# A change to a kernel

A Trainium2 kernel in raw Bass. Each change is traced through the code before it is run; then its result is given, and at the end why.

## The inputs

From the reference program:

~~~python
D_MODEL = 1024
BATCH = 1
SEQ = 1024
DEPTH = 1
DEC_BATCH = 1
DEC_SEQ = 64
PAST_LEN = 128
CHUNK = 64
D_CONV = D_MODEL
CONV_W = 31
D_GMLP = D_MODEL
GMLP_CHUNK = 128
GMLP_GROUPS = 8
GMLP_GW = D_GMLP // GMLP_GROUPS
N_HEADS = 8
HEAD_DIM = 128
N_KV = 2
GQA_G = N_HEADS // N_KV
IDX_HEADS = 8
IDX_DIM = 64
TOPK_MAX = 256
Q_BLOCK = 128
D_FF = 4 * D_MODEL
N_BRANCH = 3
EPS = 1e-6
IN_SPLIT = (2 * D_CONV, 2 * D_GMLP, N_HEADS * HEAD_DIM, N_KV * HEAD_DIM, N_KV * HEAD_DIM,
            IDX_HEADS * IDX_DIM, IDX_DIM, IDX_HEADS, N_BRANCH * D_MODEL)
IN_COLS = 2 * D_CONV + 2 * D_GMLP + N_HEADS * HEAD_DIM + 2 * N_KV * HEAD_DIM + IDX_HEADS * IDX_DIM + IDX_DIM + IDX_HEADS + N_BRANCH * D_MODEL
kernel_name = 'hybrid_stream_conv_gmlp_dsa_step'
_drawn_inputs = setup_inputs
def setup_inputs(seed: int = 0) -> dict:
    key = jax.random.key(seed)
    ks = iter(jax.random.split(key, 40))
    nrm = lambda shape, scale: scale * jax.random.normal(next(ks), shape, jnp.float32)
    D = D_MODEL
    return {
        'x_prompt': nrm((BATCH, SEQ, D), 1.0),
        'x_sample': nrm((DEC_BATCH, DEC_SEQ, D), 1.0),
        'c_prompt': nrm((BATCH, D), 1.0),
        'c_sample': nrm((DEC_BATCH, D), 1.0),
        'cache_k': nrm((DEPTH, DEC_BATCH, PAST_LEN, N_KV, HEAD_DIM), 1.0),
        'cache_v': nrm((DEPTH, DEC_BATCH, PAST_LEN, N_KV, HEAD_DIM), 1.0),
        'cache_kidx': nrm((DEPTH, DEC_BATCH, PAST_LEN, IDX_DIM), 1.0),
        'cache_conv': nrm((DEPTH, DEC_BATCH, CONV_W - 1, D_CONV), 0.5),
        'w_ada': nrm((DEPTH, D, 6 * D), 0.5 * D ** -0.5),
        'b_ada': nrm((DEPTH, 6 * D), 0.1),
        'g_norm1': 1.0 + nrm((DEPTH, D), 0.05),
        'w_in': nrm((DEPTH, D, IN_COLS), D ** -0.5),
        'w_dw': nrm((DEPTH, CONV_W, D_CONV), CONV_W ** -0.5),
        'b_dw': nrm((DEPTH, D_CONV), 0.02),
        'ln_c_g': 1.0 + nrm((DEPTH, D_CONV), 0.05),
        'ln_c_b': nrm((DEPTH, D_CONV), 0.02),
        'w_pa': nrm((DEPTH, D_CONV, D), D_CONV ** -0.5),
        'ln_v_g': 1.0 + nrm((DEPTH, D_GMLP), 0.05),
        'ln_v_b': nrm((DEPTH, D_GMLP), 0.02),
        'w_s': nrm((DEPTH, GMLP_GROUPS, GMLP_CHUNK, GMLP_CHUNK), GMLP_CHUNK ** -0.5),
        'b_s': 1.0 + nrm((DEPTH, GMLP_GROUPS, GMLP_CHUNK), 0.1),
        'w_pb': nrm((DEPTH, D_GMLP, D), D_GMLP ** -0.5),
        'g_q': 1.0 + nrm((DEPTH, HEAD_DIM), 0.05),
        'g_k': 1.0 + nrm((DEPTH, HEAD_DIM), 0.05),
        'w_pc': nrm((DEPTH, N_HEADS * HEAD_DIM, D), (N_HEADS * HEAD_DIM) ** -0.5),
        'w_o': nrm((DEPTH, D, D), D ** -0.5),
        'g_norm2': 1.0 + nrm((DEPTH, D), 0.05),
        'w_1': nrm((DEPTH, D, D_FF), D ** -0.5),
        'b_1': nrm((DEPTH, D_FF), 0.02),
        'w_2': nrm((DEPTH, D_FF, D), D_FF ** -0.5),
        'b_2': nrm((DEPTH, D), 0.02),
    }
def setup_inputs(seed=0):
    import zlib
    import numpy as np
    out = dict(_drawn_inputs(seed))
    spreads = {}
    factors = {'cache_k': 3.787,
     'cache_v': 2.789,
     'b_dw': 8.0,
     'ln_c_g': 8.0,
     'ln_c_b': 32.914,
     'ln_v_b': 2.909,
     'b_s': 4.396,
     'g_q': 8.0,
     'b_1': 6.128,
     'b_2': 47.329,
     'g_norm2': 3.456}
    for name, (base, spread) in spreads.items():
        noise = np.random.default_rng([zlib.crc32(name.encode()), seed]).standard_normal(out[name].shape)
        drawn = base * np.exp(spread * noise) if base else spread * noise
        out[name] = __import__('jax').numpy.asarray(drawn.astype(out[name].dtype))
    for name, factor in factors.items():
        out[name] = (out[name] * factor).astype(out[name].dtype)
    return out
~~~

## The kernel

This version passes the check below. Parts that the changes do not touch are left out, as marked.

~~~python
from contextlib import ExitStack
import concourse.bass as bass
from concourse import mybir
ALU = mybir.AluOpType
ACT = mybir.ActivationFunctionType
AX_X = mybir.AxisListType.X
F32 = mybir.dt.float32
F32R = mybir.dt.float32r
I32 = mybir.dt.int32
P = 128
D = 1024
KT = D // P
SEQ, DEC, PAST = 1024, 64, 128
TT = SEQ // P
CH = 3
CW = 364
NT = CH * CW
TOK = SEQ + DEC
# ... lines 19 to 23 left out
IH, IDIM = 8, 64
# ... lines 25 to 47 left out
N_U = N_GATE + 3 * KT
N_VG = N_U + KT
N_PC = N_VG + KT
# ... lines 51 to 56 left out
R_GN1, R_BDW, R_LCG, R_LCB, R_LVG, R_LVB, R_GN2, R_B2 = (KT * i for i in range(8))
# ... lines 58 to 60 left out
R_N = R_GK + 1
# ... lines 62 to 77 left out
def wait(eng, sem, value):
    if isinstance(value, int) and value <= 0:
        return
    eng.wait_ge(sem, value)
class Order:
    def __init__(self, eng, sem):
        self.eng, self.sem, self.n = eng, sem, 0
    def mark(self, ins):
        self.n += 1
        ins.then_inc(self.sem, 1)
    def settle(self):
        self.eng.wait_ge(self.sem, self.n)
def hybrid_stream_step(nc, x_prompt, x_sample, c_prompt, c_sample, cache_k, cache_v, cache_kidx, cache_conv,
# ... lines 91 to 93 left out
                       new_k_s, new_v_s, new_ki_s, new_conv_s, new_gv_s):
    with ExitStack() as ctx:
        def sem(name):
            return ctx.enter_context(nc.semaphore(name))
        base = 16640
        at = [base]
        def put(name, shape, dt=F32, offset=None):
            size = 4
            for s in shape[1:]:
                size *= s
            if offset is None:
                offset = at[0]
                at[0] += (size + 31) // 32 * 32
            return nc.alloc_sbuf_tensor_at(name, shape, dt, offset=offset)
        o_xa = at[0]
        xa = put("xa", [P, 2, KT, NT], F32R)
# ... lines 110 to 115 stand in the diff
        score = put("score", [P, SW])
        o_ap = at[0]
        apad = put("apad", [P, KT, APW])
        xT = put("xT", [P, KT, NT], offset=o_ap)
        qiT = put("qiT", [P, IH * IDIM // P, NT], offset=o_ap)
        kiT = put("kiT", [P, NKEY], offset=o_ap + 4 * (IH * IDIM // P) * NT)
        zT = put("zT", [P, KT, NT], offset=o_ap)
        probs1 = put("probs1", [P, G, SEQ], offset=o_ap)
        kT = put("kT", [P, NKV, NKEY])
        vtok = put("vtok", [P, TT + 2, NKV * DH])
        at[0] = max(at[0], o_b + 8 * KT * NT)
# ... lines 127 to 129 left out
        st = put("st", [P, 5, (TT + 1) * P])
        ident = put("ident", [P, P])
        mean_d = put("mean_d", [P, P])
        mean_h = put("mean_h", [P, P])
        o_dist = at[0]
        dist = put("dist", [P, SEQ])
        dist01 = put("dist01", [P, 3 * P])
        wmT = put("wmT", [P, KT, P])
# ... lines 138 to 142 left out
        par = put("par", [P, R_N])
# ... lines 144 to 154 left out
        one = put("one", [P, 1])
# ... lines 156 to 168 left out
        acc = ctx.enter_context(nc.psum_tensor("acc", [P, 2, CH, 512], F32))
        aux = ctx.enter_context(nc.psum_tensor("aux", [P, 2, 512], F32))
        xT_d = nc.dram_tensor("xT_d", [P, KT, NT], F32).ap()
        gate_d = nc.dram_tensor("gate_d", [3 * KT, P, NT], F32).ap()
        u_d = nc.dram_tensor("u_d", [KT, P, NT], F32).ap()
        q_d = nc.dram_tensor("q_d", [H, P, NT], F32).ap()
        ya_d = nc.dram_tensor("ya_d", [KT, P, NT], F32).ap()
        yb_d = nc.dram_tensor("yb_d", [KT, P, NT], F32).ap()
        m_d = nc.dram_tensor("m_d", [KT, P, NT], F32).ap()
        w_load = [sem("w_load0"), sem("w_load1")]
        w_hi, w_split = sem("w_hi"), sem("w_split")
        prod = sem("prod")
        ev_act = sem("ev_act")
        ev_dve = sem("ev_dve")
        o_dve, o_pool = sem("o_dve"), sem("o_pool")
        par_ld, par_tr, par_ok = sem("par_ld"), sem("par_tr"), sem("par_ok")
        ones_ok, iota_ok, dist_ok = sem("ones_ok"), sem("iota_ok"), sem("dist_ok")
        x_ld = [sem(f"x_ld{i}") for i in range(3)]
        x_tr, x_eva, x_evd, xs_d = sem("x_tr"), sem("x_eva"), sem("x_evd"), sem("xs_d")
# ... lines 188 to 194 stand in the diff
        kw_tr, kw_ev, ki_ok = sem("kw_tr"), sem("kw_ev"), sem("ki_ok")
        kc_ld, kc_tr, kc_ev = sem("kc_ld"), sem("kc_tr"), sem("kc_ev")
        cv_ld = sem("cv_ld")
        ws_ld, ws_tr, ws_eva, ws_evd, ws_ok = (sem(n) for n in ("ws_ld", "ws_tr", "ws_eva", "ws_evd", "ws_ok"))
# ... lines 199 to 207 left out
        kv_tr, kv_ev, k_out, q_st, out_dma = sem("kv_tr"), sem("kv_ev"), sem("k_out"), sem("q_st"), sem("out_dma")
        ln_sq, ln_mm, ln_mean, ln_var, ln_rt, ln_ok = (sem(n) for n in (
            "ln_sq", "ln_mm", "ln_mean", "ln_var", "ln_rt", "ln_ok"))
        lnc_c, lnc_n, lnc_s = sem("lnc_c"), sem("lnc_n"), sem("lnc_s")
# ... lines 212 to 218 stand in the diff
        pt_tr, pt_eva, pt_evd, pv_mm = sem("pt_tr"), sem("pt_eva"), sem("pt_evd"), sem("pv_mm")
        o_hi, o_lo = sem("o_hi"), sem("o_lo")
        g_ld, br_ld, m_st = ([sem(f"{n}{j}") for j in range(2)] for n in ("g_ld", "br_ld", "m_st"))
        br_hi, br_lo, mp_ld, m_ok, m_hi, m_lo = (sem(n) for n in ("br_hi", "br_lo", "mp_ld", "m_ok", "m_hi", "m_lo"))
# ... lines 223 to 231 left out
        def stage(i, n=NT, p=P):
            return st[0:p, i, 0:n]
        def chunks(ap):
            return ap.rearrange("p (c n) -> p c n", c=CH)
        def product(s, m=P):
            return acc[0:m, s, :, 0:CW]
# ... lines 238 to 245 left out
        def dist_of(t):
            first = SEQ - P - P * (1 if t == TT else t)
# ... lines 248 to 355 left out
        def _(pool):
            own = Order(pool, o_pool)
            own.mark(nc.gpsimd.memset(ident[:, :], 0.0))
            nc.gpsimd.memset(mean_d[:, :], 1.0 / D).then_inc(ones_ok, 1)
# ... lines 360 to 363 left out
            nc.gpsimd.memset(xT[:, :, TOK:NT], 0.0).then_inc(ones_ok, 1)
# ... lines 365 to 367 left out
            def split_tile(n, count, s, m=P, k=KT):
                pool.wait_ge(w_load[s], 16 * count)
                wait(pool, prod, n - 1)
                part = raw[:, s, 0:k, 0:m]
                nc.gpsimd.tensor_tensor(whi[:, s, 0:k, 0:m], part, one[:, 0:1].unsqueeze(2).broadcast_to([P, k, m]),
                                        ALU.mult).then_inc(w_hi, 1)
                pool.wait_ge(w_hi, n + 1)
                nc.gpsimd.tensor_tensor(wlo[:, s, 0:k, 0:m], part, whi[:, s, 0:k, 0:m].bitcast(F32),
                                        ALU.subtract).then_inc(w_split, 1)
# ... lines 377 to 380 left out
            def lo_parts(x, first):
                for k in range(KT):
                    pool.wait_ge(h_hi, first + k + 1)
                    nc.gpsimd.tensor_tensor(x[:, 1, k, :], stage(1 + 3 * (k % 2)), x[:, 0, k, :].bitcast(F32),
                                            ALU.subtract).then_inc(h_lo, 1)
# ... lines 386 to 389 left out
            nc.gpsimd.affine_select(out=wmT[:, :, :], in_=wmT[:, :, :], compare_op=ALU.is_ge, fill=0.0,
                                    base=0, pattern=[[0, KT], [1, P]], channel_multiplier=-1).then_inc(ws_ok, 1)
            with pool.Fori(0, (N_GLU - 1) // 2) as i:
# ... lines 393 to 396 left out
            with pool.Fori(0, KT) as i:
                for j in range(2):
                    split_pair(N_GLU + 2, i, j)
                pool.wait_ge(ev_act, 2 * i + (N_GLU + 2))
                nc.gpsimd.tensor_tensor(apad[:, bass.ds(i, 1), HIST:HIST + SEQ], st[:, 2:3, 0:SEQ],
                                        st[:, 3:4, 0:SEQ], ALU.mult)
                nc.gpsimd.tensor_tensor(apad[:, bass.ds(i, 1), APW - DEC:APW], st[:, 2:3, SEQ:TOK],
                                        st[:, 3:4, SEQ:TOK], ALU.mult).then_inc(glu_done, 1)
            with pool.Fori(0, (N_VG - N_GATE) // 2) as i:
                for j in range(2):
                    split_pair(N_GATE + 2, i, j)
# ... lines 408 to 415 stand in the diff
                pool.wait_ge(rs_ok, i + 1)
                part = probs(a, h)
                nc.gpsimd.tensor_scalar(part, part, ri[0:part.shape[0], i % H:i % H + 1], None, ALU.mult).then_inc(pr_ok, 1)
            for b, (n0, x) in enumerate(((N_PC + 2, xb), (N_PB + 2, xa))):
                with pool.Fori(0, KT // 2) as i:
                    for j in range(2):
                        pool.wait_ge(br_hi, 2 * i + (KT * b + j + 1))
                        nc.gpsimd.tensor_tensor(x[:, 1, bass.ds(2 * i + j, 1), :], st[:, 2 + j:3 + j, 0:NT],
                                                x[:, 0, bass.ds(2 * i + j, 1), :].bitcast(F32),
                                                ALU.subtract).then_inc(br_lo, 1)
                        split_pair(n0, i, j)
            with pool.Fori(0, KT // 2) as i:
                for j in range(2):
                    pool.wait_ge(m_hi, 2 * i + (j + 1))
                    nc.gpsimd.tensor_tensor(xb[:, 1, bass.ds(2 * i + j, 1), :], st[:, 4:5, 0:NT],
                                            xb[:, 0, bass.ds(2 * i + j, 1), :].bitcast(F32),
                                            ALU.subtract).then_inc(m_lo, 1)
# ... lines 433 to 435 left out
            with pool.Fori(0, KT // 2) as i:
                for j in range(2):
                    pool.wait_ge(sq_ok, 2 * i + (KT + j + 1))
                    pool.wait_ge(sq_add, 2 * i + (j + 1))
                    nc.gpsimd.tensor_tensor(stage(2), stage(2), stage(j), ALU.add).then_inc(sq_add, 1)
                    split_pair(N_WO + 2, i, j)
            lo_parts(xb, KT)
            def hidden_lo(m, j):
                pool.wait_ge(f_hi, m + 1)
                nc.gpsimd.tensor_tensor(xf[:, 1, j, :], stage(2 + j % 2), xf[:, 0, j, :].bitcast(F32),
                                        ALU.subtract).then_inc(f_lo, 1)
# ... lines 447 to 465 left out
        def _(act):
# ... lines 467 to 469 left out
            for t in range(TT + 1):
                act.wait_ge(x_tr, 2 * t + 1)
                r = rows(t)
                nc.scalar.activation(xT[:, 0:4, P * t:P * t + r],
                                     aux[:, 0, 0:4 * r].rearrange("p (k n) -> p k n", k=4), ACT.Copy).then_inc(x_eva, 1)
            def rms_and_hi(src, x, first):
                for k in range(KT):
                    wait(act, sq_mm, first + max(k - 1, 0))
                    nc.scalar.activation(stage(k % 2), src[:, k, :], ACT.Square).then_inc(sq_ok, 1)
                act.wait_ge(sq_mm, first + KT)
                root_and_hi(x, first)
            def root_and_hi(x, first):
                nc.scalar.activation(chunks(stage(2)), product(1), ACT.Sqrt, bias=eps[:, 0:1]).then_inc(rt_ok, 1)
                for k in range(KT):
                    act.wait_ge(h_ok, first + k + 1)
# ... lines 485 to 507 left out
            def qk_tile(n, s, idx):
                act.wait_ge(prod, n + 1)
                wait(act, qk_ok, idx)
                nc.scalar.activation(chunks(stage(0)), product(s), ACT.Copy)
                nc.scalar.activation(chunks(stage(1)), product(s), ACT.Square).then_inc(ev_act, 1)
                for c in range(CH):
                    act.wait_ge(qk_mm, CH * idx + (c + 1))
                    nc.scalar.activation(st[:, 2, CW * c:CW * (c + 1)], aux[:, c % 2, 0:CW], ACT.Sqrt,
                                         bias=eps[:, 0:1]).then_inc(qk_rt, 1)
            for j in range(NKV):
                qk_tile(N_KV + j, (N_KV + j) % 2, j)
                act.wait_ge(kv_ev, CH * (j + 1))
                act.dma_start(new_k_p[0, 0, :, j, :].rearrange("(t p) d -> p t d", p=P),
                              st[:, 4, 0:SEQ].rearrange("p (t d) -> p t d", t=TT)).then_inc(k_out, 16)
                act.dma_start(new_k_s[0, 0, :, j, :], st[0:DEC, 4, SEQ:SEQ + DH]).then_inc(k_out, 16)
            for j in range(NKV):
                n = N_KV + NKV + j
                act.wait_ge(prod, n + 1)
                act.wait_ge(qk_ok, NKV)
                wait(act, kv_tr, CH * (NKV + j) if j else 0)
                nc.scalar.activation(chunks(stage(0)), product(n % 2), ACT.Copy).then_inc(ev_act, 1)
            act.wait_ge(kv_ev, CH * 2 * NKV)
            act.dma_start(new_v_p[0, 0].rearrange("(t p) n d -> p t (n d)", p=P), vtok[:, 0:TT, :]).then_inc(out_dma, 16)
            act.dma_start(new_v_s[0, 0].rearrange("j n d -> j (n d)"), vtok[0:DEC, TT + 1, :]).then_inc(out_dma, 16)
# ... lines 532 to 540 left out
            for i, (t, c, w, h) in enumerate(SCORES):
                act.wait_ge(sc_mm, i + 1)
                wait(act, sc_add, i - 1)
# ... lines 544 to 546 left out
            with act.Fori(0, KT) as i:
                act.wait_ge(prod, 2 * i + (N_GLU + 1))
                act.wait_ge(glu_done, i + 1)
                nc.scalar.activation(chunks(stage(2)), product(N_GLU % 2), ACT.Copy).then_inc(ev_act, 1)
                act.wait_ge(prod, 2 * i + (N_GLU + 2))
                nc.scalar.activation(chunks(stage(3)), product((N_GLU + 1) % 2), ACT.Sigmoid).then_inc(ev_act, 1)
            act.wait_ge(sc_add, NSC)
            def gate_pair(i):
                for j in range(2):
                    act.wait_ge(prod, 2 * i + (N_GATE + 1 + j))
                    wait(act, gate_st[j], 16 * i)
                    nc.scalar.activation(chunks(stage(j)), product((N_GATE + j) % 2), ACT.Sigmoid).then_inc(ev_act, 1)
                    act.wait_ge(ev_act, 2 * i + (N_GATE + 1 + j))
# ... lines 560 to 562 left out
            with act.Fori(1, 3 * KT // 2) as i:
                gate_pair(i)
            with act.Fori(0, KT // 2) as i:
                for j in range(2):
                    act.wait_ge(prod, 2 * i + (N_U + 1 + j))
                    act.wait_ge(gate_st[j], 16 * i + 16 * 3 * KT // 2)
                    nc.scalar.activation(chunks(stage(j)), product((N_U + j) % 2), ACT.Gelu_apprx_tanh).then_inc(ev_act, 1)
                    act.wait_ge(ev_act, 2 * i + (N_U + 1 + j))
                    act.dma_start(u_d[bass.ds(2 * i + j, 1)].rearrange("a p n -> p (a n)"), stage(j)).then_inc(gate_st[j], 16)
            for j in range(2):
                act.wait_ge(gate_st[j], 16 * 4 * KT // 2)
            act.wait_ge(ada_mm, ADA1 + MODS - MOD1)
            act.dma_start(bs_row[:, :, :], b_s[0:1]).then_inc(bs_ld, 16)
            def layer_norm_stats(src, nth):
                first = KT * nth
# ... lines 578 to 584 stand in the diff
                act.wait_ge(ln_var, nth + 1)
                nc.scalar.activation(stage(4), stage(3), ACT.Sqrt, bias=eps[:, 0:1]).then_inc(ln_rt, 1)
            act.wait_ge(conv_ok, KT)
            act.wait_ge(tail_ev, 4)
            act.dma_start(new_conv_p[0, 0], st[0:HIST, 4, 0:D]).then_inc(tl_st, 16)
            act.dma_start(new_conv_s[0, 0], st[0:HIST, 3, 0:D]).then_inc(tl_st, 16)
            layer_norm_stats(apad, 0)
            act.wait_ge(iota_ok, 1)
            nc.scalar.activation(dist[:, :], dist[:, :], ACT.Abs).then_inc(dist_ok, 1)
            def swish_pair(i):
                for j in range(2):
                    act.wait_ge(lnc_n, 2 * i + (j + 1))
                    nc.scalar.activation(stage(j), stage(j), ACT.Silu, bias=par[:, bass.ds(2 * i + (R_LCB + j), 1)],
                                         scale=par[:, bass.ds(2 * i + (R_LCG + j), 1)]).then_inc(lnc_s, 1)
                    act.wait_ge(lnc_s, 2 * i + (j + 1))
# ... lines 600 to 633 stand in the diff
                    act.wait_ge(lg_mm, H * (t - 1))
                act.dma_start((qt, qt2)[t % 2][:, :, 0:rows(t)],
                              q_d[:, :, P * t:P * t + rows(t)].rearrange("h p n -> p h n")).then_inc(q_ld[t % 2], 16)
            load_q(0)
            load_q(1)
            def attended(a):
# ... lines 640 to 642 left out
                nc.scalar.activation(xa[:, 0, G * n:G * n + G, P * t:P * t + r],
                                     acc[:, n, 2, 0:G * r].rearrange("p (h q) -> p h q", h=G), ACT.Copy).then_inc(o_hi, 1)
            for nxt, h, a, blocks in attention_steps():
                for b in blocks:
                    i = FIRST[a] + b
                    if i % 2 == 0:
# ... lines 649 to 651 left out
                        wait(act, pv_mm, i - 1)
                        nc.scalar.activation(st[0:kr, 4, 0:G * r], aux[0:kr, 0, 0:G * r], ACT.Copy).then_inc(pt_eva, 1)
                if h == 0 and a >= 1:
                    attended(a - 1)
                if nxt is not None:
                    i = G * nxt + h
                    act.wait_ge(lg_mx, i + 1)
                    part = probs(nxt, h)
# ... lines 660 to 666 left out
            def branch_pair(b, i):
                for j in range(2):
# ... lines 669 to 672 left out
                    if b == 2:
                        wait(act, m_ok, idx - (KT + 1))
                    act.dma_start(stage(j), gate_d[bass.ds(2 * i + (gate + j), 1)].rearrange("a p n -> p (a n)"))\
                       .then_inc(g_ld[j], 16)
                    if b:
                        wait(act, m_ok, idx - KT)
                        if b == 2:
                            wait(act, m_lo, 2 * i + j)
                        act.dma_start(stage(4), m_d[bass.ds(2 * i + j, 1)].rearrange("a p n -> p (a n)")).then_inc(mp_ld, 16)
                    if b < 2:
                        wait(act, br_lo, idx - 1)
# ... lines 684 to 686 left out
                        nc.scalar.activation((xb, xa)[b][:, 0, bass.ds(2 * i + j, 1), :], st[:, 2 + j:3 + j, 0:NT],
                                             ACT.Copy).then_inc(br_hi, 1)
                        act.wait_ge(m_ok if b else ev_dve, idx + 1 - (KT if b else 0))
                        act.dma_start(m_d[bass.ds(2 * i + j, 1)].rearrange("a p n -> p (a n)"), stage(j)).then_inc(m_st[j], 16)
                    else:
                        act.wait_ge(m_ok, idx + (1 - KT))
                        nc.scalar.activation(xb[:, 0, bass.ds(2 * i + j, 1), :], st[:, 4:5, 0:NT], ACT.Copy).then_inc(m_hi, 1)
            act.wait_ge(o_lo, len(ATT))
            for b in range(3):
                if b == 1:
                    act.wait_ge(prod, N_PB)
                if b == 2:
                    act.wait_ge(prod, N_PA)
# ... lines 700 to 740 left out
        def _(dve):
            own = Order(dve, o_dve)
# ... lines 743 to 806 left out
            def norm_qk(idx, out_pieces, gain):
# ... lines 808 to 810 left out
                for out, a, b in out_pieces:
                    ins = nc.vector.scalar_tensor_tensor(out, st[:, 0, a:b], gain, st[:, 3, a:b], ALU.mult, ALU.mult)
# ... lines 813 to 836 left out
            for i, (t, c, w, h) in enumerate(SCORES):
                dve.wait_ge(sc_relu, i + 1)
                out = score_of(t)[:, c:c + w]
                part = st[0:rows(t), i % 2, 0:w]
# ... lines 841 to 887 left out
            with dve.Fori(0, KT) as i:
                row = apad[:, bass.ds(i, 1), :].rearrange("p a n -> p (a n)")
# ... lines 890 to 897 left out
                for a, b in halves:
                    nc.vector.tensor_scalar(conv[:, a:b], row[:, 1 + a:1 + b], tap[:, 1:2], par[:, bass.ds(i + R_BDW, 1)],
                                            ALU.mult, ALU.add).then_inc(conv_ch, 1)
                for m, w in enumerate(list(range(2, CONV_W)) + [0]):
                    for c, (a, b) in enumerate(halves):
                        dve.wait_ge(conv_ch, 2 * CONV_W * i + (2 * m + c + 1))
                        nc.vector.scalar_tensor_tensor(conv[:, a:b], row[:, w + a:w + b], tap[:, w:w + 1], conv[:, a:b],
                                                       ALU.mult, ALU.add).then_inc(conv_ch, 1)
# ... lines 906 to 908 left out
                nc.vector.tensor_copy(row[:, SEQ:TOK], conv[:, CONV_N - DEC:CONV_N]).then_inc(conv_ok, 1)
# ... lines 910 to 914 left out
            def layer_norm_stats(nth):
                dve.wait_ge(ln_mean, nth + 1)
                step(nc.vector.tensor_tensor(stage(3), stage(2), stage(2), ALU.mult))
                step(nc.vector.scalar_tensor_tensor(chunks(stage(3)), product(1), 1.0, chunks(stage(3)),
                                                    ALU.mult, ALU.subtract))
                nc.vector.tensor_scalar(stage(3), stage(3), 0.0, None, ALU.max).then_inc(ln_var, 1)
                dve.wait_ge(ln_rt, nth + 1)
                nc.vector.reciprocal(stage(3), stage(4)).then_inc(ln_ok, 1)
                dve.wait_ge(ln_ok, nth + 1)
# ... lines 924 to 929 left out
            def centre_pair(i):
                for j in range(2):
                    wait(dve, ya_st[j], 16 * i)
                    nc.vector.tensor_tensor(st[:, j:j + 1, 0:NT], apad[:, bass.ds(2 * i + j, 1), 0:NT], st[:, 2:3, 0:NT],
                                            ALU.subtract).then_inc(lnc_c, 1)
                    dve.wait_ge(lnc_c, 2 * i + (j + 1))
                    nc.vector.tensor_tensor(stage(j), stage(j), stage(3), ALU.mult).then_inc(lnc_n, 1)
# ... lines 937 to 939 left out
            dve.wait_ge(lnc_n, KT)
            dve.wait_ge(dist_ok, 1)
            for u, t in enumerate(STILES):
                r, w = rows(t), WIDTH[t]
                sc, bar = score_of(t), s_cand[0:r, u:u + 1].bitcast(F32)
                tie, rank, more = st[0:r, 2, 0:w], st[0:r, 3, 0:w], s_cnt[0:r, u:u + 1]
                own.mark(nc.vector.tensor_scalar(tie, sc, bar, None, ALU.is_equal))
                step(nc.vector.tensor_scalar(rank, sc, bar, 0.0, ALU.is_gt, ALU.add, accum_out=more))
                own.mark(nc.vector.tensor_scalar(more, more, -1.0, float(TOPK_S if t == TT else TOPK), ALU.mult, ALU.add))
                step(nc.vector.tensor_tensor_scan(rank, tie, tie, 0.0, ALU.add, ALU.max))
                step(nc.vector.scalar_tensor_tensor(tie, rank, more, tie, ALU.is_le, ALU.mult))
                step(nc.vector.scalar_tensor_tensor(tie, sc, bar, tie, ALU.is_gt, ALU.add))
                step(nc.vector.tensor_scalar(tie, tie, 0.5, BIG, ALU.is_lt, ALU.mult))
                step(nc.vector.tensor_tensor(sc, tie, dist_of(t), ALU.add))
            for t in range(2):
                own.mark(nc.vector.tensor_copy(dist01[:, t * P:t * P + WIDTH[t]], dist_of(t)))
            own.settle()
            for t in range(2):
                own.mark(nc.vector.memset(dist01[0:CHUNK, t * P + WIDTH[t] - CHUNK:t * P + WIDTH[t]], BIG))
# ... lines 959 to 992 stand in the diff
                dve.wait_ge(pr_exp, i + 1)
                nc.vector.reciprocal(ri[0:r, i % H:i % H + 1], rs[0:r, i % H:i % H + 1]).then_inc(rs_ok, 1)
            def attended(a):
# ... lines 996 to 998 left out
                cols = xa[:, :, G * n:G * n + G, P * t:P * t + r]
                nc.vector.tensor_tensor(cols[:, 1], acc[:, n, 2, 0:G * r].rearrange("p (h q) -> p h q", h=G),
                                        cols[:, 0].bitcast(F32), ALU.subtract).then_inc(o_lo, 1)
            for nxt, h, a, blocks in attention_steps():
                if nxt is not None:
                    i = G * nxt + h
                    t, n = ATT[nxt]
                    part = probs(nxt, h)
# ... lines 1007 to 1010 left out
                    nc.vector.scalar_tensor_tensor(part, bias_of(t), -float(2.0 ** (-8.0 * (i % H + 1) / H)),
                                                   acc[0:r, h % 2, :, :].rearrange("p c n -> p (c n)")[:, 0:w],
                                                   ALU.mult, ALU.add).then_inc(lg_ev, 1)
# ... lines 1014 to 1019 left out
                for b in blocks:
                    j = FIRST[a] + b
                    if j % 2:
# ... lines 1023 to 1025 left out
                        wait(dve, pv_mm, j - 1)
# ... lines 1027 to 1033 left out
            for b in range(3):
                def gated_pair(i):
                    for j in range(2):
                        n = (N_PC, N_PB, N_PA)[b]
                        dve.wait_ge(prod, 2 * i + (n + j + 1))
                        dve.wait_ge(g_ld[j], 16 * (i + (KT // 2 * b + 1)))
                        ins = nc.vector.tensor_tensor(chunks(stage(j)), product((n + j) % 2), chunks(stage(j)), ALU.mult)
# ... lines 1041 to 1045 left out
                        nc.vector.tensor_tensor(stage(j) if b == 1 else stage(4), stage(j), stage(4), ALU.add).then_inc(m_ok, 1)
# ... lines 1047 to 1049 left out
            with dve.Fori(0, KT // 2) as i:
                for j in range(2):
                    dve.wait_ge(prod, 2 * i + (N_WO + j + 1))
                    for part, c0, c1, g in pieces((N_WO + j) % 2):
                        row = x1T[:, bass.ds(2 * i + j, 1), c0:c1].rearrange("p a (c n) -> p (a c) n", n=part.shape[2])
                        ins = nc.vector.scalar_tensor_tensor(row, part, mod[:, g, bass.ds(2 * i + (M_G1 + j), 1)], row,
# ... lines 1056 to 1065 left out
            def hidden_group(g, last):
                for j in range(1, FG + 1 - last):
                    square(FG * g + j, j % FG)
                for j in range(KT):
                    n = N_GRP + FG - last + j
                    dve.wait_ge(prod, GT * g + (n + 1))
                    for part, c0, c1, grp in pieces(n % 2):
                        row = flat(x1T[:, j, c0:c1], part.shape[2])
                        ins = nc.vector.scalar_tensor_tensor(row, part, mod[:, grp, M_G2 + j:M_G2 + j + 1], row,
# ... lines 1075 to 1086 left out
        def _(pe):
# ... lines 1088 to 1200 left out
            def to_tokens(src, first, done):
                for m, (tiles, bank) in enumerate(((range(0, 4), 0), (range(4, 8), 1), ((TT,), 0))):
                    if m == 2:
                        pe.wait_ge(done, first + 1)
                    for q, t in enumerate(tiles):
                        part = src(t)
                        last = nc.tensor.transpose(aux[0:part.shape[1], bank, P * q:P * (q + 1)], part, ident[:, :])
                    yield last
            pe.wait_ge(kc_ev, 1)
            pe.wait_ge(ws_eva, 1)
            for j in range(NKV):
                pe.wait_ge(ev_act, N_KV + j - 1)
                gemm(N_KV + j, (N_KV + j) % 2, xa)
                if j:
                    pe.wait_ge(kv_ev, CH * j)
# ... lines 1216 to 1220 left out
            for j in range(NKV):
                n = N_KV + NKV + j
                pe.wait_ge(ev_act, n - 1)
                gemm(n, n % 2, xa)
                pe.wait_ge(ev_act, n + 1)
                pe.wait_ge(kv_ev, CH * (NKV + j))
                for last in to_tokens(lambda t: st[:, 0, P * t:P * t + rows(t)], CH * (NKV + j), kv_ev):
                    last.then_inc(kv_tr, 1)
            pe.wait_ge(kv_ev, CH * 2 * NKV)
            with pe.Fori(0, H // 2) as i:
                for j in range(2):
                    pe.wait_ge(ev_act, 2 * i + (N_Q + j - 1))
                    gemm(2 * i + (N_Q + j), (N_Q + j) % 2, xa)
                    head_means(2 * i + (NKV + j))
            pe.wait_ge(ev_act, N_GLU)
            pe.wait_ge(ki_ok, 1)
            pe.wait_ge(qk_rt, CH * (NKV + H))
            for i, (t, c, w, h) in enumerate(SCORES):
                wait(pe, sc_relu, i - 1)
                half = IDIM * (h % 2)
                nc.tensor.matmul(aux[0:rows(t), i % 2, 0:w], qiT[half:half + IDIM, h // 2, P * t:P * t + rows(t)],
                                 kiT[half:half + IDIM, kcol(t) + c:kcol(t) + c + w], start=True, stop=True).then_inc(sc_mm, 1)
# ... lines 1243 to 1250 left out
            with pe.Fori(0, (N_VG - N_GATE) // 2) as i:
                for j in range(2):
                    pe.wait_ge(ev_act, 2 * i + (N_GATE + j - 1))
                    gemm(2 * i + (N_GATE + j), (N_GATE + j) % 2, xa)
                    modulate(i, j)
            def layer_norm_sums(src, nth):
                for k in range(KT):
                    for c in range(CH):
                        nc.tensor.matmul(acc[:, 0, c, 0:CW], mean_d[:, :], src[:, k, CW * c:CW * (c + 1)],
                                         start=(k == 0), stop=(k == KT - 1))
                    pe.wait_ge(ln_sq, KT * nth + k + 1)
                    for c in range(CH):
                        last = nc.tensor.matmul(acc[:, 1, c, 0:CW], mean_d[:, :], st[:, k % 2, CW * c:CW * (c + 1)],
                                                start=(k == 0), stop=(k == KT - 1))
                    last.then_inc(ln_mm, 1)
            pe.wait_ge(conv_ok, KT)
            pe.wait_ge(ev_act, N_VG)
            pe.wait_ge(mod_ok, 4)
            for m in range(4):
                if m >= 2:
                    pe.wait_ge(tail_ev, m - 1)
                for k in range(4):
                    last = nc.tensor.transpose(aux[0:HIST, m % 2, P * k:P * (k + 1)], ctail[:, 4 * (m % 2) + k, m // 2, :],
                                               ident[:, :])
# ... lines 1275 to 1308 stand in the diff
                t, n = ATT[a]
                r, w, i = rows(t), WIDTH[t], G * a + h
                if i % H == 0:
                    pe.wait_ge(q_ld[t % 2], 16 * (t // 2 + 1))
                wait(pe, lg_ev, i - 1)
                for c in range(0, w, 512):
                    last = nc.tensor.matmul(acc[0:r, h % 2, c // 512, 0:min(512, w - c)], (qt, qt2)[t % 2][:, i % H, 0:r],
                                            kT[:, n, kcol(t) + c:kcol(t) + min(c + 512, w)], start=True, stop=True)
                last.then_inc(lg_mm, 1)
            def transposes(a, b):
# ... lines 1319 to 1321 left out
                wait(pe, (pt_eva, pt_evd)[i % 2], i // 2)
                for h in range(G):
                    if b == 0:
                        pe.wait_ge(pr_ok, G * a + h + 1)
                    last = nc.tensor.transpose(aux[0:kr, i % 2, r * h:r * (h + 1)], probs(a, h)[:, col:col + kr],
                                               ident[0:r, 0:r])
                last.then_inc(pt_tr, 1)
            def values(a, b):
# ... lines 1330 to 1334 left out
                if b == 0:
                    wait(pe, o_lo, a - 1)
                nc.tensor.matmul(acc[:, n, 2, 0:G * r], vtok[0:kr, kt, DH * n:DH * (n + 1)],
                                 st[0:kr, 4, 512 * (i % 2):512 * (i % 2) + G * r],
                                 start=(b == 0), stop=(b == len(kts) - 1)).then_inc(pv_mm, 1)
            for nxt, h, a, blocks in attention_steps():
                if nxt is not None:
                    logits(nxt, h)
                for b in blocks:
                    transposes(a, b)
                    if b:
                        values(a, b - 1)
# ... lines 1347 to 1352 stand in the diff
            gemm_pairs(N_WO, KT, xb, ev_dve, 3 * KT, m_lo, 0)
            pe.wait_ge(sq_add, KT + 1)
            for c in range(CH):
                last = nc.tensor.matmul(acc[:, 1, c, 0:CW], mean_d[:, :], st[:, 2, CW * c:CW * (c + 1)],
# ... lines 1357 to 1360 left out
            def hidden_group(g, first, last):
                n = N_GRP
                for j in range(1, FG + 1 - last):
                    if j <= 2 and not (first and j == 2):
                        if not first:
                            pe.wait_ge(ev_dve, KT * g + (4 * KT + j - 2))
                    else:
                        pe.wait_ge(ev_act, FG * g + (N_PC + j - 1))
                    gemm(GT * g + n, n % 2, xb)
                    n += 1
                for j in range(KT):
                    if j < 2:
                        pe.wait_ge(ev_act, FG * g + (N_PC + FG - last + j))
# ... lines 1374 to 1384 left out
            for t in range(TT + 1):
                r = rows(t)
                for half, done in ((0, y_eva), (1, y_evd)):
                    wait(pe, done, t)
# ... lines 1389 to 1414 left out
~~~

## The check

Each version is built for the chip and then run in the instruction-level simulator with its race detector on. The run must end, and the outputs must be finite and agree with the reference within bounds. A version can fail by a data race, a semaphore race, a deadlock, NaN or inf, wrong values, a read of memory that it has not written, or a refusal by the build. The simulator fills memory that was never written with NaN and refuses most reads of bytes that still belong to an earlier tile.

## Change 1, to the kernel above

~~~diff
--- before.py
+++ after.py
@@ -110,6 +110,8 @@
         x1T = put("x1T", [P, KT, NT], offset=o_xa)
         xf = put("xf", [P, 2, FG, NT], F32R, offset=o_xa + 4 * KT * NT)
         wada = put("wada", [P, ADA1, KT, 2 * P], offset=o_xa)
+        vgc, vgt, mixed = (put(n, [P, 2, (TT + 1) * P], offset=o_xa + 8 * m * (TT + 1) * P)
+                           for m, n in enumerate(("vgc", "vgt", "mixed")))
         o_b = at[0]
         xb = put("xb", [P, 2, KT, NT], F32R)
         at[0] = o_b
@@ -188,7 +190,7 @@
         silu_ok, ada_mm, mod_ok = sem("silu_ok"), sem("ada_mm"), sem("mod_ok")
         ada_ld = [sem(f"ada_ld{s}") for s in range(ADA1)]
         wmod_ld = [sem("wmod_ld0"), sem("wmod_ld1")]
-        u_ld = sem("u_ld")
+        u_ld = [sem("u_ld0"), sem("u_ld1")]
         sq_ok, sq_mm, rt_ok = sem("sq_ok"), sem("sq_mm"), sem("rt_ok")
         sq_add = sem("sq_add")
         h_ok, h_hi, h_lo = sem("h_ok"), sem("h_hi"), sem("h_lo")
@@ -212,7 +214,10 @@
         ya_st = [sem("ya_st0"), sem("ya_st1")]
         tail_tr, tail_ev, tl_st = sem("tail_tr"), sem("tail_ev"), sem("tl_st")
         vg_ch, vg_ok, vg_tr, vg_ev = sem("vg_ch"), sem("vg_ok"), sem("vg_tr"), sem("vg_ev")
-        mix_mm, mix_ev, yb_ok, yb_st, gv_st = (sem(n) for n in ("mix_mm", "mix_ev", "yb_ok", "yb_st", "gv_st"))
+        mix_mm, mix_ev, yb_ok, yb_st = (sem(n) for n in ("mix_mm", "mix_ev", "yb_ok", "yb_st"))
+        gv_st = [sem("gv_st0"), sem("gv_st1")]
+        xa_ok = sem("xa_ok")
+        v_add = sem("v_add")
         q_ld = [sem("q_ld0"), sem("q_ld1")]
         lg_mm, lg_ev, lg_mx = sem("lg_mm"), sem("lg_ev"), sem("lg_mx")
         pr_exp, rs_ok, pr_ok = sem("pr_exp"), sem("rs_ok"), sem("pr_ok")
@@ -408,8 +413,18 @@
             pool.wait_ge(ada_mm, ADA1 + MODS - MOD1)
             nc.gpsimd.iota(dist[:, :], pattern=[[-1, SEQ]], base=SEQ - P, channel_multiplier=1,
                            allow_small_or_imprecise_dtypes=True).then_inc(iota_ok, 1)
+            pool.wait_ge(ya_st[0], 16 * KT // 2)
+            pool.wait_ge(ln_ok, 1)
+            for s in (0, 4):
+                nc.gpsimd.memset(stage(s), 0.0).then_inc(v_add, 1)
             with pool.Fori(0, KT // 2) as i:
                 for j in range(2):
+                    for m in range(2):
+                        pool.wait_ge(ln_sq, 2 * i + (KT + j + 1))
+                        pool.wait_ge(v_add, 4 * i + (2 * j + m + 1))
+                        total = st[:, 4 * m:4 * m + 1, 0:NT]
+                        part = zT[:, bass.ds(2 * i + j, 1), :] if m == 0 else st[:, 1:2, 0:NT]
+                        nc.gpsimd.tensor_tensor(total, total, part, ALU.add).then_inc(v_add, 1)
                     split_pair(N_VG + 2, i, j)
             for i in range(len(ATT) * G):
                 a, h = divmod(i, G)
@@ -578,7 +593,9 @@
                 for k in range(KT):
                     wait(act, ln_mm, first + max(k - 1, 0))
                     nc.scalar.activation(stage(k % 2), src[:, k, 0:NT], ACT.Square).then_inc(ln_sq, 1)
-                act.wait_ge(ln_mm, first + KT)
+                mean_and_root(nth)
+            def mean_and_root(nth):
+                act.wait_ge(ln_mm, KT + nth)
                 if nth == 1:
                     act.wait_ge(mask_ok, 1)
                 nc.scalar.activation(chunks(stage(2)), product(0), ACT.Copy).then_inc(ln_mean, 1)
@@ -600,34 +617,49 @@
                     act.dma_start(ya_d[bass.ds(2 * i + j, 1)].rearrange("a p n -> p (a n)"), stage(j)).then_inc(ya_st[j], 16)
             with act.Fori(0, KT // 2) as i:
                 swish_pair(i)
-            with act.Fori(0, KT // 2) as i:
-                for j in range(2):
-                    act.wait_ge(prod, 2 * i + (N_VG + j + 1))
-                    nc.scalar.activation(zT[:, bass.ds(2 * i + j, 1), :].rearrange("p a (c n) -> p (a c) n", c=CH),
-                                         product((N_VG + j) % 2), ACT.Gelu_apprx_tanh).then_inc(ev_act, 1)
-            act.wait_ge(ev_act, N_PC)
-            act.wait_ge(ya_st[0], 16 * KT // 2)
             act.wait_ge(ya_st[1], 16 * KT // 2)
-            layer_norm_stats(zT, 1)
-            with act.Fori(0, KT // 2) as i:
-                for j in range(2):
-                    act.wait_ge(vg_ok, 2 * i + (j + 1))
-                    act.dma_start(zT[:, bass.ds(2 * i + j, 1), :].rearrange("p a n -> p (a n)"),
-                                  u_d[bass.ds(2 * i + j, 1)].rearrange("a p n -> p (a n)")).then_inc(u_ld, 16)
-                    act.wait_ge(vg_ev, 6 * i + (3 * j + 3))
-                    act.dma_start(new_gv_s[0, 0, :, bass.ds(2 * P * i + P * j, P)],
-                                  st[0:DEC, 1, SEQ:SEQ + P]).then_inc(gv_st, 16)
+            for k in range(KT):
+                act.wait_ge(prod, N_VG + k + 1)
+                nc.scalar.activation(chunks(zT[:, k, :]), product((N_VG + k) % 2), ACT.Gelu_apprx_tanh).then_inc(ev_act, 1)
+                act.wait_ge(ev_act, N_VG + k + 1)
+                act.wait_ge(v_add, 2 * k + 2)
+                nc.scalar.activation(stage(1), zT[:, k, :], ACT.Square).then_inc(ln_sq, 1)
+            mean_and_root(1)
+            def load_u(i, j):
+                act.wait_ge(vg_ok, 2 * i + (j + 1))
+                act.dma_start(zT[:, bass.ds(2 * i + j, 1), :].rearrange("p a n -> p (a n)"),
+                              u_d[bass.ds(2 * i + j, 1)].rearrange("a p n -> p (a n)")).then_inc(u_ld[j % 2], 16)
+            def store_gv(i, j):
+                act.wait_ge(vg_ev, 6 * i + (3 * j + 3))
+                act.dma_start(new_gv_s[0, 0, :, bass.ds(2 * P * i + P * j, P)],
+                              vgt[0:DEC, j % 2, SEQ:SEQ + P]).then_inc(gv_st[j % 2], 16)
+            def store_yb(i, j):
+                wait(act, yb_ok, 2 * i + (j + 1))
+                act.dma_start(yb_d[bass.ds(2 * i + j, 1)].rearrange("a p n -> p (a n)"),
+                              zT[:, bass.ds(2 * i + j, 1), :].rearrange("p a n -> p (a n)")).then_inc(yb_st, 16)
+            def mix_pair(i, first=False, last=False):
+                for j in range(2):
+                    if not (first and j == 0):
+                        store_yb(i, j - 1)
+                    if not (last and j):
+                        load_u(i, j + 1)
+                        store_gv(i, j + 1)
                     for m, (a, b) in enumerate(((0, 512), (512, SEQ), (SEQ, TOK))):
                         act.wait_ge(mix_mm, 6 * i + (3 * j + m + 1))
                         if m == 0:
-                            act.wait_ge(yb_ok, 2 * i + (j + 1))
-                        nc.scalar.activation(st[:, 4, a:b], aux[:, (m + 1) % 2, 0:b - a], ACT.Copy).then_inc(mix_ev, 1)
-                    act.wait_ge(yb_ok, 2 * i + (j + 2))
-                    act.dma_start(yb_d[bass.ds(2 * i + j, 1)].rearrange("a p n -> p (a n)"),
-                                  zT[:, bass.ds(2 * i + j, 1), :].rearrange("p a n -> p (a n)")).then_inc(yb_st, 16)
+                            wait(act, yb_ok, 2 * i + (j - 1))
+                        nc.scalar.activation(mixed[:, j, a:b], acc[:, j, m, 0:b - a], ACT.Copy).then_inc(mix_ev, 1)
+            load_u(0, 0)
+            store_gv(0, 0)
+            mix_pair(0, first=True)
+            with act.Fori(1, KT // 2 - 1) as i:
+                mix_pair(i)
+            mix_pair(KT // 2 - 1, last=True)
+            store_yb(KT // 2 - 1, 1)
             act.wait_ge(q_st, 16 * H)
             act.wait_ge(out_dma, 16 * 4)
-            act.wait_ge(gv_st, 16 * KT)
+            for j in range(2):
+                act.wait_ge(gv_st[j], 16 * KT // 2)
             act.wait_ge(yb_st, 16 * KT)
             def load_q(t):
                 if t >= 2:
@@ -959,34 +991,49 @@
             own.settle()
             dve.sem_inc(mask_ok, 1)
             layer_norm_stats(1)
-            own.mark(nc.vector.memset(st[:, 4, TOK:NT], 0.0))
-            own.mark(nc.vector.memset(st[:, 0, NT:(TT + 1) * P], 0.0))
+            for j in range(2):
+                own.mark(nc.vector.memset(mixed[:, j, TOK:NT], 0.0))
+                own.mark(nc.vector.memset(vgc[:, j, NT:(TT + 1) * P], 0.0))
             own.settle()
-            dve.wait_ge(ln_ok, 2)
-            dve.sem_inc(yb_ok, 1)
-            def mix_pair(i):
+            def normalised(i, j):
+                row = zT[:, bass.ds(2 * i + j, 1), :].rearrange("p a n -> p (a n)")
+                out = vgc[:, j % 2, 0:NT]
+                wait(dve, vg_tr, 6 * i + 3 * (j - 1))
+                nc.vector.tensor_tensor(out, row, stage(2), ALU.subtract).then_inc(vg_ch, 1)
+                dve.wait_ge(vg_ch, 4 * i + (2 * j + 1))
+                nc.vector.tensor_tensor(out, out, stage(3), ALU.mult).then_inc(vg_ch, 1)
+                dve.wait_ge(vg_ch, 4 * i + (2 * j + 2))
+                nc.vector.tensor_scalar(out, out, par[:, bass.ds(2 * i + (R_LVG + j), 1)],
+                                        par[:, bass.ds(2 * i + (R_LVB + j), 1)], ALU.mult, ALU.add).then_inc(vg_ok, 1)
+            def by_token(i, j):
+                wait(dve, gv_st[j % 2], 16 * (i + j // 2))
+                wait(dve, mix_mm, 6 * i + 3 * (j - 1))
+                for m, (a, w) in enumerate(((0, 512), (512, 512), (SEQ, P))):
+                    dve.wait_ge(vg_tr, 6 * i + (3 * j + m + 1))
+                    nc.vector.tensor_copy(vgt[:, j % 2, a:a + w], aux[:, m % 2, 0:w]).then_inc(vg_ev, 1)
+            def mix_pair(i, last=False):
                 for j in range(2):
                     row = zT[:, bass.ds(2 * i + j, 1), :].rearrange("p a n -> p (a n)")
-                    wait(dve, vg_tr, 6 * i + 3 * j)
-                    nc.vector.tensor_tensor(stage(0), row, stage(2), ALU.subtract).then_inc(vg_ch, 1)
-                    dve.wait_ge(vg_ch, 4 * i + (2 * j + 1))
-                    nc.vector.tensor_tensor(stage(0), stage(0), stage(3), ALU.mult).then_inc(vg_ch, 1)
-                    dve.wait_ge(vg_ch, 4 * i + (2 * j + 2))
-                    nc.vector.tensor_scalar(stage(0), stage(0), par[:, bass.ds(2 * i + (R_LVG + j), 1)],
-                                            par[:, bass.ds(2 * i + (R_LVB + j), 1)], ALU.mult, ALU.add).then_inc(vg_ok, 1)
-                    wait(dve, gv_st, 16 * (2 * i + j))
-                    wait(dve, mix_mm, 6 * i + 3 * j)
-                    for m, (a, w, r) in enumerate(((0, 512, P), (512, 512, P), (SEQ, P, P))):
-                        dve.wait_ge(vg_tr, 6 * i + (3 * j + m + 1))
-                        nc.vector.tensor_copy(st[0:r, 1, a:a + w], aux[0:r, m % 2, 0:w]).then_inc(vg_ev, 1)
+                    if not last:
+                        normalised(i, j + 2)
+                    if not (last and j):
+                        by_token(i, j + 1)
                     dve.wait_ge(mix_ev, 6 * i + (3 * j + 3))
-                    dve.wait_ge(u_ld, 16 * (2 * i + (j + 1)))
-                    nc.vector.tensor_tensor(row, row, stage(4), ALU.mult).then_inc(yb_ok, 1)
+                    dve.wait_ge(u_ld[j], 16 * (i + 1))
+                    nc.vector.tensor_tensor(row, row, mixed[:, j, 0:NT], ALU.mult).then_inc(yb_ok, 1)
+            normalised(0, 0)
+            normalised(0, 1)
+            by_token(0, 0)
             mix_pair(0)
-            with dve.Fori(1, KT // 2) as i:
+            with dve.Fori(1, KT // 2 - 1) as i:
                 mix_pair(i)
-            dve.wait_ge(gv_st, 16 * KT)
-            own.settle()
+            mix_pair(KT // 2 - 1, last=True)
+            for j in range(2):
+                dve.wait_ge(gv_st[j], 16 * KT // 2)
+            dve.wait_ge(yb_ok, KT)
+            for half in range(2):
+                nc.vector.tensor_scalar(xa[:, half, :, TOK:NT], one[:, 0:1].unsqueeze(2).broadcast_to([P, KT, NT - TOK]),
+                                        0.0, None, ALU.mult).then_inc(xa_ok, 1)
             dve.wait_ge(yb_st, 16 * KT)
             def one_over_sum(i):
                 r = rows(i // H)
@@ -1275,34 +1322,51 @@
                 last.then_inc(tail_tr, 1)
             layer_norm_sums(apad, 0)
             pe.wait_ge(ln_ok, 1)
-            pe.wait_ge(lnc_n, KT)
             gemm_pairs(N_VG, KT, xa, ev_act, N_VG)
             pe.wait_ge(ev_act, N_PC)
-            layer_norm_sums(zT, 1)
+            pe.wait_ge(v_add, 2 * KT + 2)
+            for m in range(2):
+                for c in range(CH):
+                    last = nc.tensor.matmul(acc[:, m, c, 0:CW], mean_d[:, :], st[:, 4 * m, CW * c:CW * (c + 1)],
+                                            start=True, stop=True)
+            last.then_inc(ln_mm, 1)
             pe.wait_ge(ln_ok, 2)
             pe.wait_ge(tail_ev, 4)
             pe.wait_ge(bs_ld, 16)
             pe.wait_ge(ws_ok, 1)
-            def mix_pair(i):
-                for j in range(2):
+            def transposed(i, j, m):
+                if m == 0:
                     pe.wait_ge(vg_ok, 2 * i + (j + 1))
-                    wait(pe, mix_ev, 6 * i + 3 * j)
-                    for last in to_tokens(lambda t: st[:, 0, P * t:P * (t + 1)], 6 * i + 3 * j, vg_ev):
-                        last.then_inc(vg_tr, 1)
+                    wait(pe, vg_ev, 6 * i + 3 * j)
+                if m == 2:
+                    pe.wait_ge(vg_ev, 6 * i + (3 * j + 1))
+                for q, t in enumerate((range(0, 4), range(4, 8), (TT,))[m]):
+                    last = nc.tensor.transpose(aux[:, m % 2, P * q:P * (q + 1)], vgc[:, j % 2, P * t:P * (t + 1)], ident[:, :])
+                last.then_inc(vg_tr, 1)
+            def mix_pair(i, last_pair=False):
+                for j in range(2):
+                    more = not (last_pair and j)
+                    if more:
+                        transposed(i, j + 1, 0)
+                        transposed(i, j + 1, 1)
                     g = bass.ds(2 * i + j, 1)
+                    pe.wait_ge(vg_ev, 6 * i + (3 * j + 3))
+                    wait(pe, mix_ev, 6 * i + 3 * (j - 1))
                     for m, tiles in enumerate((range(0, 4), range(4, 8), (TT,))):
-                        bank = (m + 1) % 2
-                        pe.wait_ge(vg_ev, 6 * i + (3 * j + min(m + 2, 3)))
-                        if m == 2:
-                            pe.wait_ge(mix_ev, 6 * i + (3 * j + 1))
                         for q, t in enumerate(tiles):
                             r = rows(t)
-                            out = aux[:, bank, P * q:P * q + r]
-                            nc.tensor.matmul(out, st[:, 1, P * t:P * (t + 1)], wmT[:, g, 0:r], start=True, stop=False)
+                            out = acc[:, j, m, P * q:P * q + r]
+                            nc.tensor.matmul(out, vgt[:, j, P * t:P * (t + 1)], wmT[:, g, 0:r], start=True, stop=False)
                             last = nc.tensor.matmul(out, ones_row[:, :], bs_row[:, g, 0:r], start=False, stop=True)
                         last.then_inc(mix_mm, 1)
-            with pe.Fori(0, KT // 2) as i:
+                        if more and m == 0:
+                            transposed(i, j + 1, 2)
+            for m in range(3):
+                transposed(0, 0, m)
+            mix_pair(0)
+            with pe.Fori(1, KT // 2 - 1) as i:
                 mix_pair(i)
+            mix_pair(KT // 2 - 1, last_pair=True)
             pe.wait_ge(ev_act, N_PC)
             pe.wait_ge(mix_ev, CH * KT)
             def logits(a, h):
@@ -1347,6 +1411,7 @@
                 if a >= 0 and h == G - 1:
                     values(a, FIRST[a + 1] - FIRST[a] - 1)
             pe.wait_ge(o_lo, len(ATT))
+            pe.wait_ge(xa_ok, 2)
             gemm_pairs(N_PC, KT, xa, ev_dve, 0)
             gemm_pairs(N_PB, KT, xb, ev_dve, KT, br_lo, 0)
             gemm_pairs(N_PA, KT, xa, ev_dve, 2 * KT, br_lo, KT)
~~~

### Trace

1. The hunks, in order.
- SBUF: `vgc`, `vgt`, `mixed`, each [P, 2, 1152] fp32, are laid over `xa` at `o_xa` + 0, 9216 and 18432.
- Semaphores: `u_ld` and `gv_st` become pairs; `xa_ok` and `v_add` are new.
- GpSimd: zeroes `stage(0)` and `stage(4)`, then adds `zT[k]` into slot 0 and `st[:, 1]` into slot 4, counted on `v_add`.
- ScalarE: `mean_and_root` waits `ln_mm >= KT + nth`. Gelu and Square are interleaved per k. The mix loop is pipelined, reading `acc[:, j, m]` into `mixed`.
- VectorE: pad memsets on `mixed` and `vgc`, `normalised`, `by_token`, zeroing of the `xa` pad, `yb_ok` without its first increment.
- TensorE: `pe.wait_ge(lnc_n, KT)` is removed; six sum matmuls; `transposed` writes `aux`; mix matmuls write `acc`; `xa_ok >= 2` precedes the `N_PC` gemms.

2. Overlay on `xa`. The three tensors end at 27648 bytes, inside half 0 of `xa` (8·1092·4 = 34944). Is `xa` still read? Its last reader before the overlay is written is the `N_VG` gemm. VectorE's memsets follow `layer_norm_stats(1)`, which waits `ln_mean >= 2`; that needs `ln_mm >= 9`, issued after `pe.wait_ge(ev_act, N_PC)`. The gemms are complete by then.

3. `ln_mm`. For nth 0, `KT + 0` = 8 equals the old `first + KT`. For nth 1 the single `last.then_inc(ln_mm, 1)` gives 9 = `KT + 1`. The Trainium skill, TensorE page, states that matmuls complete in program order, so one increment covers all six.

4. `v_add` counts. The memsets give 1 and 2. Tile k adds give 2k+3 and 2k+4; the last gives 18 = `2 * KT + 2`, which TensorE waits for.
- k=0, m=0 waits `v_add >= 1`: the memset of slot 0, the next in GpSimd's queue order. m=1 waits 2, the memset of slot 4.
- k=0, m=0 waits `ln_sq >= 9`, the Square of k=0, which follows `act.wait_ge(ev_act, N_VG + 1)`, so `zT[0]` is written.
- k=1, m=0 waits 3, its own predecessor on slot 0. k=7, m=1 waits 16: the k=6 add on slot 4. The formula 4i+2j+m+1 gives 4·3+2+1+1 = 16, matching.
- ScalarE's Square k waits `v_add >= 2k+2`: for k=1 that is 4, the add that read `stage(1)` for k=0. The write-after-read is closed.

5. Who uses `stage(4)` between the GpSimd memset and the sum matmul? The memset waits `ya_st[0] >= 64` and `ln_ok >= 1`, so the nth 0 reciprocal that read slot 4 is done. `new_conv_p` reads `st[0:HIST, 4]` under `tl_st`; the VectorE lines 924 to 929 that may wait on it are left out. The mask loop uses slots 2 and 3 only. Slot 0: the last `swish_pair` store from it is covered by `ya_st[0]`. Slot 1: ScalarE keeps `ya_st[1] >= 64`.

6. `zT` lies at `o_ap`, over `apad`, which `centre_pair` reads. Does the removed `pe.wait_ge(lnc_n, KT)` free a Gelu write too early? ScalarE's `swish_pair` waits `lnc_n >= 8` on its last trip, before any Gelu. The gemms write `acc`; VectorE's read of `product(1)` precedes `ln_ok >= 1`, which TensorE still waits for. ScalarE's read of `product(0)` precedes `ln_mean`, upstream of `ln_ok`.

7. The sum matmuls overwrite `acc[:, 0]` and `acc[:, 1]` after `ev_act >= N_PC`. The Sqrt writes `stage(4)` after `ln_var >= 2`, downstream of the matmul that read it. `stage(2)` is written after `mask_ok`. Summing over k first and then multiplying by `mean_d` = 1/D gives the same mean.

8. Mix pipeline, g = 2i+j, three counts per g.
- `normalised(g)` writes `vgc[g%2]` and waits `vg_tr >= 3g-3`: all transposes through g−2. For g=2 the wait is 3.
- `transposed(g, 0)` waits `vg_ok >= g+1` and `vg_ev >= 3g`, so both `aux` banks were copied out for g−1. m=2 waits `3g+1`, the copy of bank 0. While m=2 writes bank 0, VectorE reads bank 1 only; the m=2 copy waits `vg_tr >= 3g+3`.
- `by_token(g)` writes `vgt[g%2]` after `mix_mm >= 3g-3` (mix g−2 done) and `gv_st[g%2] >= 16·(g//2)`. For (i, j=2): 16(i+1), g=2i+2. For (i, 1): 16i. Each slot has one store in flight.
- Mix matmuls of g wait `vg_ev >= 3g+3` and `mix_ev >= 3g-3`, so `acc[:, j]` was read for g−2. `acc[:, j, m]` is one bank each. ScalarE reads bank m after `mix_mm >= 3g+m+1` while TensorE writes bank m+1.
- Each `start=True` clears bank bits, but each pair of matmuls completes its group before the next opens.
- ScalarE writes `mixed[j]` after `yb_ok >= g-1`, the multiply of g−2. With no initial increment, multiply g gives g+1; `store_yb` waits g+1.

9. `u_ld[j]`: `load_u(g)` waits `vg_ok >= g+1`, so `zT[g]` was read. Multiply g waits 16(i+1). Could load g+2 fill that count early? Load g+2 is issued in ScalarE's step g+1, after `store_yb(g)` waits `yb_ok >= g+1`. One load per semaphore is in flight.

10. Deadlock? VectorE step g: `normalised(g+2)` needs transposes of g complete, `by_token(g+1)` needs `vg_tr >= 3g+6`. TensorE step g issues that after mix m=0 of g, needing `vg_ev >= 3g+3` (earlier) and `3g+4` (the first copy of `by_token(g+1)`, which needs `vg_tr >= 3g+4`, and `mix_mm >= 3g` from TensorE step g−1). `mix_ev >= 3g-3` comes from ScalarE step g−2. ScalarE step g: `store_yb(g-1)` needs VectorE step g−1, which needs `mix_ev >= 3g` from ScalarE step g−1. `store_gv(g+1)` needs `vg_ev >= 3g+6`, from `by_token(g+1)`, whose `gv_st` wait is the store of g−1, already issued. Totals: `vg_tr`, `vg_ev`, `mix_mm` reach 24, `gv_st[j]` 64, `yb_st` 128. No cycle.

11. Pad zeroing of `xa`. It waits `gv_st` and `yb_ok >= 8`, behind `mix_ev >= 24` and all TensorE readers. The instruction is `one` broadcast × 0.0 into the float32r view. Does `attended` write the rest? It writes `xa[:, 0]` and `xa[:, 1]` over tokens 0..TOK; the pad TOK:NT comes only from this instruction, so the gemms read bytes written under `xa`. ScalarE's first `xa` write follows its waits on `gv_st` and `yb_st >= 128`, downstream of the last multiply of `mixed`.

12. Pad reads: `mixed[:, j, 0:NT]` needs TOK:NT, memset. `vgc` NT:1152 is memset and settled. `vgt` is written over 0:1152 by the three copies.

13. Weighing. No certain fault shows in the printed lines. The riskiest new access is GpSimd's memset of `stage(4)` against the `new_conv_p` store, whose closing `tl_st` wait is not printed; `pool.wait_ge(ya_st[0], 16 * KT // 2)` orders it behind `centre_pair`. Lesser risks are the build's handling of the broadcast write into float32r and the semaphore checks on the counts. The version is expected to pass.

Verdict before the run: it passes the check (chance of passing: 62 in 100).

### Result

The version passed the check.

## Why change 1 passed

A near version read memory that it had not written, or went out of bounds:

~~~text
RuntimeError: Attempt to read data for sbuf tensor xa_49 (id: 6) accessed memory that's potentially conflicting with
  - vgc_53 (line 107, 
~~~

From that version to this one:

~~~diff
--- before.py
+++ after.py
@@ -217,4 +217,5 @@
         mix_mm, mix_ev, yb_ok, yb_st = (sem(n) for n in ("mix_mm", "mix_ev", "yb_ok", "yb_st"))
         gv_st = [sem("gv_st0"), sem("gv_st1")]
+        xa_ok = sem("xa_ok")
         v_add = sem("v_add")
         q_ld = [sem("q_ld0"), sem("q_ld1")]
@@ -617,13 +618,11 @@
             with act.Fori(0, KT // 2) as i:
                 swish_pair(i)
-            with act.Fori(0, KT // 2) as i:
-                for j in range(2):
-                    act.wait_ge(prod, 2 * i + (N_VG + j + 1))
-                    nc.scalar.activation(zT[:, bass.ds(2 * i + j, 1), :].rearrange("p a (c n) -> p (a c) n", c=CH),
-                                         product((N_VG + j) % 2), ACT.Gelu_apprx_tanh).then_inc(ev_act, 1)
-                    act.wait_ge(ev_act, 2 * i + (N_VG + j + 1))
-                    act.wait_ge(v_add, 4 * i + (2 * j + 2))
-                    act.wait_ge(ya_st[1], 16 * KT // 2)
-                    nc.scalar.activation(st[:, 1:2, 0:NT], zT[:, bass.ds(2 * i + j, 1), :], ACT.Square).then_inc(ln_sq, 1)
+            act.wait_ge(ya_st[1], 16 * KT // 2)
+            for k in range(KT):
+                act.wait_ge(prod, N_VG + k + 1)
+                nc.scalar.activation(chunks(zT[:, k, :]), product((N_VG + k) % 2), ACT.Gelu_apprx_tanh).then_inc(ev_act, 1)
+                act.wait_ge(ev_act, N_VG + k + 1)
+                act.wait_ge(v_add, 2 * k + 2)
+                nc.scalar.activation(stage(1), zT[:, k, :], ACT.Square).then_inc(ln_sq, 1)
             mean_and_root(1)
             def load_u(i, j):
@@ -1032,4 +1031,8 @@
             for j in range(2):
                 dve.wait_ge(gv_st[j], 16 * KT // 2)
+            dve.wait_ge(yb_ok, KT)
+            for half in range(2):
+                nc.vector.tensor_scalar(xa[:, half, :, TOK:NT], one[:, 0:1].unsqueeze(2).broadcast_to([P, KT, NT - TOK]),
+                                        0.0, None, ALU.mult).then_inc(xa_ok, 1)
             dve.wait_ge(yb_st, 16 * KT)
             def one_over_sum(i):
@@ -1409,4 +1412,5 @@
                     values(a, FIRST[a + 1] - FIRST[a] - 1)
             pe.wait_ge(o_lo, len(ATT))
+            pe.wait_ge(xa_ok, 2)
             gemm_pairs(N_PC, KT, xa, ev_dve, 0)
             gemm_pairs(N_PB, KT, xb, ev_dve, KT, br_lo, 0)
~~~

The weakest place is the overlay of `vgc`, `vgt` and `mixed` on `xa`. They cover bytes 0 to 27648 of half 0, whose rows are 4368 bytes each (1092·4). That takes in the pad columns `TOK:NT` of rows 0 to 5, since row 5 ends at 26208 and row 6's pad starts at 30560.

`attended` rewrites only the token columns `P * t:P * t + r`. `gemm_pairs(N_PC, KT, xa, ev_dve, 0)` then reads `xa` again. The body of `gemm` is left out, but `product` spans `CH * CW` = `NT` columns.

The deciding rule is the check's own: most reads of bytes that still belong to an earlier tile are refused. The write `nc.vector.tensor_scalar(xa[:, half, :, TOK:NT], ...)` puts the pad back under the name `xa`. `pe.wait_ge(xa_ok, 2)` orders the gemms behind both halves.

The near version lacks both lines. Its message names a read of `xa_49` conflicting with `vgc_53`. The reading instruction is not named; it is likely the first `N_PC` gemm. In the kernel before the change, the mix stage used `st`, so the pad kept what earlier writers left under `xa`.

On a chip the stale pad would likely reach only pad columns of the product (not run).

The trace in hindsight. The forecast was right. Step 11 decided it: "the pad TOK:NT comes only from this instruction", which is the write the near version lacked. Step 13 ranked the `stage(4)` memset above the `xa` pad as the riskiest access, while the near version failed on the pad. Step 5 rested on left-out VectorE lines for the `tl_st` wait, and step 13 closed it through `ya_st[0]` on that assumption. Step 11 relied on the unprinted `gemm` and on the partly left-out `attended`. The run settles, for the simulator only, the `stage(4)` ordering, the semaphore counts, and that the build accepts the broadcast write into the float32r view.

To carry over. When new scratch tensors are laid over a buffer that is read again later under its old name, list every byte the later reader covers, pad columns included. Find a write under that name for each, made after the scratch tensors' last write there and ordered before the read, here by a semaphore.
